# A change to a kernel

A Trainium2 kernel in raw Bass. Each change is traced through the code before it is run; then its result is given, and at the end why.

## The inputs

From the reference program:

~~~python
D_MODEL = 2048
BATCH = 1
SEQ = 256
DEPTH = 2
N_EVEN = (DEPTH + 1) // 2
N_ODD = DEPTH // 2
RMS_EPS = 1e-6
HG_HEADS = 8
HG_KDIM = 128
HG_VDIM = D_MODEL // 2 // HG_HEADS
HG_CHUNK = 64
HG_K_TOTAL = HG_HEADS * HG_KDIM
HG_V_TOTAL = HG_HEADS * HG_VDIM
SB_HEADS = 8
SB_HEAD_DIM = D_MODEL // 2 // SB_HEADS
SB_BLOCK = 128
SB_TOTAL = SB_HEADS * SB_HEAD_DIM
AB_SIZES = (HG_K_TOTAL, HG_K_TOTAL, HG_V_TOTAL, HG_V_TOTAL, SB_TOTAL, SB_TOTAL, SB_TOTAL)
AB_IN_DIM = sum(AB_SIZES)
AB_SPLITS = tuple(int(v) for v in np.cumsum(AB_SIZES)[:-1])
MIX_WIDTH = HG_V_TOTAL + SB_TOTAL
POOL_WINDOWS = (2, 4, 8, 16)
N_POOL_GROUPS = len(POOL_WINDOWS)
POOL_GROUP = D_MODEL // N_POOL_GROUPS
FFN_HIDDEN = -(-8 * D_MODEL // (3 * 256)) * 256
kernel_name = 'hgrn2_stickbreak_pool_hybrid'
_drawn_inputs = setup_inputs
def setup_inputs(seed: int = 0) -> dict:
    key = jax.random.key(seed)
    ks = jax.random.split(key, 14)
    f32 = jnp.float32
    nrm = lambda k, shape, fan_in: jax.random.normal(k, shape, f32) * (fan_in ** -0.5)
    return {
        'x': jax.random.normal(ks[0], (BATCH, SEQ, D_MODEL), f32),
        'mix_norm': 1.0 + 0.02 * jax.random.normal(ks[1], (DEPTH, D_MODEL), f32),
        'ffn_norm': 1.0 + 0.02 * jax.random.normal(ks[2], (DEPTH, D_MODEL), f32),
        'final_norm': 1.0 + 0.02 * jax.random.normal(ks[3], (D_MODEL,), f32),
        'ab_w_in': nrm(ks[4], (N_EVEN, D_MODEL, AB_IN_DIM), D_MODEL),
        'lb_logits': 0.1 * jax.random.normal(ks[5], (N_EVEN + 1, HG_K_TOTAL), f32),
        'hg_out_norm': 1.0 + 0.02 * jax.random.normal(ks[6], (N_EVEN, HG_VDIM), f32),
        'ab_w_out': nrm(ks[7], (N_EVEN, MIX_WIDTH, D_MODEL), MIX_WIDTH),
        'pool_w': nrm(ks[8], (N_ODD, N_POOL_GROUPS, POOL_GROUP, POOL_GROUP), POOL_GROUP),
        'pool_scale': 1.0 + 0.02 * jax.random.normal(ks[9], (N_ODD, D_MODEL), f32),
        'ffn_w_gate': nrm(ks[10], (DEPTH, D_MODEL, FFN_HIDDEN), D_MODEL),
        'ffn_w_up': nrm(ks[11], (DEPTH, D_MODEL, FFN_HIDDEN), D_MODEL),
        'ffn_w_down': nrm(ks[12], (DEPTH, FFN_HIDDEN, D_MODEL), FFN_HIDDEN),
    }
def setup_inputs(seed=0):
    import zlib
    import numpy as np
    out = dict(_drawn_inputs(seed))
    spreads = {}
    factors = {'mix_norm': 2.741,
     'ffn_norm': 3.272,
     'final_norm': 2.939,
     'lb_logits': 8.0,
     'hg_out_norm': 6.301,
     'pool_scale': 4.78}
    for name, (base, spread) in spreads.items():
        noise = np.random.default_rng([zlib.crc32(name.encode()), seed]).standard_normal(out[name].shape)
        drawn = base * np.exp(spread * noise) if base else spread * noise
        out[name] = __import__('jax').numpy.asarray(drawn.astype(out[name].dtype))
    for name, factor in factors.items():
        out[name] = (out[name] * factor).astype(out[name].dtype)
    return out
~~~

## The kernel

This version passes the check below. Parts that the changes do not touch are left out, as marked.

~~~python
from contextlib import ExitStack, contextmanager
from dataclasses import dataclass
import concourse.bass as bass
from concourse import mybir
F32 = mybir.dt.float32
F32R = mybir.dt.float32r
U32 = mybir.dt.uint32
ALU = mybir.AluOpType
ACT = mybir.ActivationFunctionType
AX = mybir.AxisListType
P = 128
TOKENS = 256
D = 2048
DT = D // P
FFN = 5632
HEADS = 8
PAIRS = HEADS // 2
EPS = 1e-6
RING = 4
AHEAD = 3
COLS = 256
DEPTH = 8
SLOT = DEPTH * COLS
QA, FA, IA, GA, QB, KB, VB = (1024 * n for n in range(7))
UNITS = (3, 2, 2, 2, 2)
WIDE = 512
WINDOWS = (2, 4, 8, 16)
GROUPS = len(WINDOWS)
SPILL = 16
HG_LINKS = 30
LEVELS = 7
S_V, J_V = (0, 12), (0, 5)
S_QK, J_QK = (4, 8, 16, 20), (1, 3, 6, 8)
HG_SLOTS, HG_JOBS = 8, 4
S_HG, J_HG = 24, 10
X_HG = 2 * PAIRS
S_OUTB, J_OUTB = S_HG + HG_SLOTS * PAIRS, J_HG + HG_JOBS * PAIRS
S_OUTA, J_OUTA = S_OUTB + 8, J_OUTB + 4
UNIT_ALL = sum(UNITS)
BLOCK, BLOCK_SUMS = 6, 4
FFN_SLOTS = 12 * UNIT_ALL + 6 * len(UNITS)
FFN_JOBS = 6 + 5 * len(UNITS)
S_FFN0, J_FFN0 = S_OUTA + 8, J_OUTA + 4
S_POOL, J_POOL = S_FFN0 + FFN_SLOTS, J_FFN0 + FFN_JOBS
S_FFN1, J_FFN1 = S_POOL + GROUPS, J_POOL + GROUPS
SLOTS, JOBS = S_FFN1 + FFN_SLOTS, J_FFN1 + FFN_JOBS
T_OUT, T_H0 = 0, 4
T_POOL = T_H0 + UNIT_ALL
T_MIX = T_POOL + 4
T_H1 = T_MIX + 4
T_HIDDEN = (T_H0, T_H1)
N_MIX0, N_FFN0, N_MIX1, N_FFN1, N_FINAL = range(5)
V_MIX, V_FFN, V_LB, V_HGN, V_ALL = 0, 32, 64, 80, 81
# ... lines 54 to 68 left out
    def first(self):
        return self.a == 1
    @property
    def homes(self):
        return (1, 0) if self.first else (0, 1)
    @property
    def final(self):
        return self.a + 2 == UNIT_ALL
PAIR_DOWN = ((0, 0), (1, 0), (0, 1), (1, 1), (2, 0), (2, 1), (3, 0), (3, 1))
AFTER = {4: 0, 5: 1, 6: 2}
# ... lines 79 to 95 left out
LAYERS = (ffn_groups(S_FFN0, J_FFN0, 0), ffn_groups(S_FFN1, J_FFN1, 1))
assert LAYERS[0][-1].down[-1][0] + 1 == S_POOL and LAYERS[1][-1].down[-1][0] + 1 == SLOTS
assert LAYERS[0][-1].j_down + 4 == J_POOL and LAYERS[1][-1].j_down + 4 == JOBS
BLOCK_OF = {k + i: (k, i) for groups in LAYERS for g in groups for k in g.blocks for i in range(BLOCK)}
def block_index(s0):
    return [k for groups in LAYERS for g in groups for k in g.blocks].index(s0)
def range_of(s0):
    return block_index(s0) % 2
# ... lines 104 to 108 left out
def places():
    free = [(s % RING, s + 1) for s in range(S_FFN0 - RING, S_FFN0)]
    laps, out, s = [S_FFN0 // RING] * RING, {}, S_FFN0
    def take():
        at, lo = free.pop(0)
        laps[at] += 1
        return Place(at, lo, laps[at])
    while s < SLOTS:
        if s in BLOCK_OF:
            out[s] = b11, b12, b22, b21 = [take() for _ in range(4)]
            free += [(b22.at, s + 3), (b11.at, s + (5 if range_of(s) == 0 else 4)), (b12.at, s + 5), (b21.at, s + 6)]
            s += BLOCK
        else:
            out[s] = [take()]
            free.append((out[s][0].at, s + 1))
            s += 1
    return out
PLACES = places()
SOURCE = (0, 0, 2, 0, 1, 3)
def split_at(t):
    return t % RING if t < S_FFN0 else (t - S_FFN0) % AHEAD
def split_free(t):
    return t + 1 - (AHEAD if t >= S_FFN0 + AHEAD else RING)
assert S_FFN0 % RING == 0
SUM_FOR = {1: 1, 3: 3, 4: 2, 5: 4}
STORES = ((0, 3 * WIDE, D), (2 * WIDE, 3 * WIDE, D))
class Count:
    def __init__(self, base, stride=0, i=0):
        self.base, self.stride, self.i = base, stride, i
    def __add__(self, k):
        return Count(self.base + k, self.stride, self.i)
    def times(self, k):
        return Count(self.base * k, self.stride * k, self.i)
    def lap(self):
        return Count(self.base // RING, self.stride // RING, self.i)
    @property
    def place(self):
        assert self.stride % RING == 0
        return self.base % RING
    @property
    def parity(self):
        assert self.stride % 2 == 0
        return self.base % 2
    @property
    def value(self):
        return self.base + self.i * self.stride if self.stride else self.base
def need(eng, semaphore, count):
    v = count.value if isinstance(count, Count) else count
    if not (isinstance(v, int) and v <= 0):
        eng.wait_ge(semaphore, v)
class Chain:
    def __init__(self, eng, sem):
        self.eng, self.sem, self.base, self.n, self.used = eng, sem, 0, 0, 0
    def link(self, ins):
        ins.then_inc(self.sem, 1)
        self.n += 1
    def settle(self):
        self.eng.wait_ge(self.sem, self.base + self.n)
    @contextmanager
    def loop(self, first, end, per):
        start = self.base + self.n
        with self.eng.Fori(first, end) as i:
            self.base, self.n = i * per + (start - first * per), 0
            yield i
            assert self.n == per, f"{self.n} links in a loop's body"
        self.base, self.n = start + (end - first) * per, 0
def one(tile):
    v = tile.value if isinstance(tile, Count) else tile
    return slice(v, v + 1) if isinstance(v, int) else bass.ds(v, 1)
def both(tile):
    v = tile.value
    return slice(v, v + 2) if isinstance(v, int) else bass.ds(v, 2)
def tiles_of(p):
    return both(p.times(2))
def trunk(nc, x, mix_norm, ffn_norm, final_norm, ab_w_in, lb_logits, hg_out_norm, ab_w_out,
          pool_w, pool_scale, w_gate, w_up, w_down, out):
    with ExitStack() as ctx:
        def sb(name, shape, dt=F32):
            return ctx.enter_context(nc.sbuf_tensor(name, shape, dt))
        def sem(name):
            return ctx.enter_context(nc.semaphore(name))
        def semaphores(name, n):
            return [sem(f"{name}{i}") for i in range(n)]
        raw = sb("raw", [P, RING, SLOT])
        hi = sb("hi", [P, RING, SLOT], F32R)
        lo = sb("lo", [P, RING, SLOT], F32R)
        xn = sb("xn", [P, 2, D])
        act = sb("act", [P, DT, 2, TOKENS], F32R)
        mid = sb("mid", [P, DT, 2, TOKENS], F32R)
        ident = sb("ident", [P, P])
        ones = sb("ones", [P, P])
        ones_r = sb("ones_r", [P, P], F32R)
        vecs = sb("vecs", [P, V_ALL + 1])
        eps = vecs[:, V_ALL:V_ALL + 1]
        rows_in = sb("rows_in", [P, 2 * P])
        vrows = rows_in[:, 0:P]
        squares = rows_in[:].bitcast(mybir.dt.bfloat16)
        small = sb("small", [P, 38])
        lbs = small[:, 0:16].rearrange("p (n k) -> p n k", n=2)
        norms = small[:, 16:26].rearrange("p (n h) -> p n h", n=5)
        rows = norms[:, N_MIX0, :]
        ssq = small[:, 26:34].rearrange("p (h m) -> p h m", h=2)
        z_scale = small[:, 34:38].rearrange("p (n h) -> p n h", n=2)
        work = sb("work", [P, 7376])
        rstd = work[:, 6416:6672]
        rstd2 = rstd.unsqueeze(1).to_broadcast((P, 2, TOKENS))
        cross = work[:, 5904:6416].rearrange("p (c t) -> p c t", c=2)
        tri = work[:, 6672:6928].rearrange("p (c t) -> p c t", c=2)
        lmask = work[:, 6928:7376].rearrange("p (l j) -> p l j", l=LEVELS)
        def pair(a):
            return work[:, a:a + 512].rearrange("p (c t) -> p c t", c=2)
        q, k, vT = pair(0), pair(512), pair(1024)
        values = work[:, 1024:2048].rearrange("p (h s v) -> p h s v", h=4, s=2)
        vnat = work[:, 1536:2048].rearrange("p (h s v) -> p h s v", h=2, s=2)
        att = work[:, 2048:2816].rearrange("p (h b t) -> p h b t", h=2, b=3)
        att_sb = work[:, 2048:2816].rearrange("p (h t) -> p h t", h=2)
        att_own = work[:, 2048:2560].rearrange("p (g t) -> p g t", g=4)
        att_cross = work[:, 2560:2816].rearrange("p (h t) -> p h t", h=2)
# ... lines 227 to 240 left out
        def sums_view(a):
            return a.rearrange("p (u d h t) -> p u d h t", u=2, d=4, h=2)
        mid_sums = mid[:, 8:16, :, :].rearrange("p k c t -> p (k c t)")
        sums = [[sums_view(mid_sums[:, 2048 * c:2048 * (c + 1)]) for c in range(2)],
                [sums_view(a[:, AHEAD, :]) for a in (hi, lo)]]
        def kept_view(a):
            return work[:, a:a + 1024].rearrange("p (d h t) -> p d h t", d=4, h=2)
        x_kept = [[[kept_view(3072), kept_view(4096)], [kept_view(5120), kept_view(6144)]],
                  [[kept_view(2048), kept_view(3072)], [kept_view(4096), kept_view(5120)]]]
        window = work[:, 5120:6656].rearrange("p (g t) -> p g t", g=GROUPS)
        across = work[:, 3072:5120]
        window_hi = hi[:, AHEAD, 0:GROUPS * 3 * P].rearrange("p (g t) -> p g t", g=GROUPS)
        window_lo = lo[:, AHEAD, 0:GROUPS * P].rearrange("p (g t) -> p g t", g=GROUPS)
        z_halves = [mid[:, 4 * n:4 * n + 4, :, :].rearrange("p k c t -> p (k c t)")
                    .rearrange("p (c h d) -> p c h d", c=2, h=2) for n in range(2)]
        main = ctx.enter_context(nc.psum_tensor("main", [P, 4, 512], F32))
        aux = ctx.enter_context(nc.psum_tensor("aux", [P, 4, 512], F32))
        def start_bank(n):
            tensor, at = ((aux, 0), (aux, 1), (aux, 2), (aux, 3), (main, 2), (main, 3), (aux, 0), (aux, 1))[n]
            return tensor[:, at, :].rearrange("p (c t) -> p c t", c=2)
        def bank(job):
            return main[:, 2 * job.parity:2 * job.parity + 2, :]
        bank_a, bank_b = main[:, 0:2, :], main[:, 2:4, :]
        bank_x, bank_q5, bank_q3, bank_q4 = (aux[:, n, :] for n in range(4))
        bank_q6, bank_p7 = main[:, 0, :], main[:, 1, :]
        x_loaded, raw_loaded = semaphores("x_loaded", 4), semaphores("raw_loaded", RING)
        out_scaled = semaphores("out_scaled", 5)
        last_half = sem("last_half")
        last_added = sem("last_added")
        ident_made = sem("ident_made")
        ones_made = sem("ones_made")
        pads_made = sem("pads_made")
        hi_ready = sem("hi_ready")
        cross_ready = sem("cross_ready")
        row_sq = sem("row_sq")
        row_rms = sem("row_rms")
        vec_T = sem("vec_T")
        vecs_ready = sem("vecs_ready")
        lb_diff = sem("lb_diff")
        lb_ready = sem("lb_ready")
# ... lines 281 to 333 left out
        sq_done = sem("sq_done")
        row_sum = sem("row_sum")
# ... lines 336 to 355 left out
        def _(sp):
            x_rows = x[0].rearrange("(h p) d -> p h d", p=P)
            def load_x(c):
                sp.dma_start(xn[:, :, WIDE * c:WIDE * (c + 1)], x_rows[:, :, WIDE * c:WIDE * (c + 1)]
                             ).then_inc(x_loaded[c], 16)
            def load(s, src, depth):
                need(sp, lo_ready, s + (1 - RING))
                size = depth * src.shape[-1]
                dst = raw[:, s.place, 0:size].rearrange("p (k c) -> p k c", k=depth)
                sp.dma_start(dst, src).then_inc(raw_loaded[s.place], 16)
            def block_rows(w, row, depth, col):
                return w[row:row + depth * P, bass.ds(col, COLS)].rearrange("(k p) c -> p k c", p=P)
            def wide_rows(w, row, col, depth=4):
                return w[row:row + depth * P, col:col + WIDE].rearrange("(k p) c -> p k c", p=P)
            def first_half(a):
                return raw[:, 0, 1024 * a:1024 * (a + 1)].rearrange("p (k c) -> p k c", k=2)
# ... lines 372 to 399 left out
            def place(p, src):
                sp.wait_ge(lo_ready, p.free)
                sp.dma_start(raw[:, p.at, :].rearrange("p (k c) -> p k c", k=4), src).then_inc(raw_loaded[p.at], 16)
            def gate_block(layer, g, k):
                for p, (row, u) in zip(PLACES[g.blocks[k]], ((0, 0), (0, 1), (1, 1), (1, 0))):
                    place(p, wide_rows(w_gate[layer], WIDE * (2 * k + row), WIDE * (g.a + u)))
            def unit(w, s, u):
                for k in range(4):
                    place(PLACES[s + k][0], wide_rows(w, WIDE * k, WIDE * u))
# ... lines 409 to 432 left out
            for h in range(2):
                for n in range(2):
                    a, b = STORES[h][n:n + 2]
                    sp.wait_ge(out_scaled[2 * h + n], 1)
                    sp.dma_start(out[0, h * P:(h + 1) * P, a:b], xn[:, h, a:b]).then_inc(out_stored, 16)
            sp.wait_ge(out_stored, 5 * 16)
        @block.gpsimd
# ... lines 440 to 497 left out
        def _(sc):
            def copy(out_, in_):
                return nc.scalar.copy(out_, in_)
            def split(s):
                need(sc, raw_loaded[s.place], (s.lap() + 1).times(16))
                need(sc, slot_used, s + (1 - RING))
                copy(hi[:, s.place, :], raw[:, s.place, :]).then_inc(hi_ready, 1)
            def prepare(t):
                if t in BLOCK_OF:
                    s0, i = BLOCK_OF[t]
                    p = PLACES[s0][SOURCE[i]]
                    if i in SUM_FOR:
                        sc.wait_ge(sum_made, BLOCK_SUMS * block_index(s0) + SUM_FOR[i])
                    else:
                        sc.wait_ge(raw_loaded[p.at], 16 * p.lap)
                else:
                    p = PLACES[t][0]
                    sc.wait_ge(raw_loaded[p.at], 16 * p.lap)
                sc.wait_ge(slot_used, split_free(t))
                copy(hi[:, split_at(t), :], raw[:, p.at, :]).then_inc(hi_ready, 1)
            def take_cross(s, job):
                need(sc, slot_used, s + 1)
                need(sc, job_emptied, job)
                copy(cross, bank(job)[:, :, TOKENS:]).then_inc(cross_ready, 1)
            def sigmoid(out_, in_, scale=1.0):
                return nc.scalar.activation(out_, in_, ACT.Sigmoid, scale=scale)
            def root(out_, in_, scale):
                return nc.scalar.activation(out_, in_, ACT.Sqrt, bias=eps, scale=scale)
# ... lines 526 to 534 left out
            def h_hi_of(c, tiles=range(4)):
                sc.wait_ge(x_T, c + 1)
                for d in tiles:
                    nc.scalar.mul(act[:, 4 * c + d, 0, :], start_bank(2 * c + d // 2)[:, d % 2, :],
                                  vecs[:, V_MIX + 4 * c + d:V_MIX + 4 * c + d + 1]).then_inc(h_hi, 1)
            h_hi_of(0, (0, 1))
            sc.wait_ge(raw_first, 16)
            copy(hi[:, 0, 0:1024], raw[:, 0, 0:1024]).then_inc(hi_first, 1)
            h_hi_of(0, (2, 3))
            sc.wait_ge(raw_loaded[0], 16)
            copy(hi[:, 0, 1024:], raw[:, 0, 1024:]).then_inc(hi_ready, 1)
            h_hi_of(1)
            split(Count(1))
# ... lines 548 to 554 left out
            for h in range(2):
# ... lines 556 to 558 left out
                else:
                    sc.wait_ge(row_sq, 1)
                nc.scalar.activation(junk, xn[:, h, :], ACT.Square, accum_out=rows[:, h:h + 1]).then_inc(row_sq, 1)
                split(Count(5 + h))
            sc.wait_ge(ident_made, 1)
# ... lines 564 to 612 left out
            def hg_last(p, j):
# ... lines 614 to 616 left out
                if j == 1:
                    need(sc, hg_pv, p + 1)
                    nc.scalar.activation(xl[0], aux[:, 0, :].rearrange("p (h t) -> p h t", h=2),
                                         ACT.Square).then_inc(hg_sq, 1)
                    need(sc, hg_sq, p + 1)
                    copy(mid[:, 6:8, 0, :], xl[0]).then_inc(sq_hi, 1)
# ... lines 623 to 635 left out
            def take_hi(k, dst, gain, o=None):
                sc.wait_ge(turned, k + 1)
                if gain is None:
                    o = aux[:, 2:4, :] if o is None else o
                    copy(dst, o.rearrange("p b (d t) -> p (b d) t", t=TOKENS)).then_inc(turn_hi, 1)
                    return
                for d in range(4):
                    ins = nc.scalar.mul(dst[:, d, :], aux[:, 2 + d // 2, (d % 2) * TOKENS:(d % 2 + 1) * TOKENS],
                                        vecs[:, gain + d:gain + d + 1])
                ins.then_inc(turn_hi, 1)
            def take_hidden(layer, u, u_local, o=None):
                take_hi(T_HIDDEN[layer] + u, mid[:, 4 * u_local:4 * u_local + 4, 0, :], None, o)
            def take_x(k, m, gain):
                take_hi(k, act[:, 4 * m:4 * m + 4, 0, :], gain + 4 * m)
            def square(norm, m):
                for h in range(2):
                    need(sc, sq_done, 8 * (norm - 1) + 2 * m + h)
                    nc.scalar.activation(squares, xn[:, h, WIDE * m:WIDE * (m + 1)], ACT.Square,
                                         accum_out=ssq[:, h, m:m + 1]).then_inc(sq_done, 1)
            def row_root(norm):
                sc.wait_ge(row_sum, norm)
                root(norms[:, norm, :], norms[:, norm, :], 1.0 / D).then_inc(row_rms, 1)
            def keep_x(k, m, gain, layer):
                sc.wait_ge(turned, k + 1)
                kept = x_kept[layer][m // 2][m % 2]
                for d in range(4):
                    ins = nc.scalar.mul(kept[:, d].rearrange("p h t -> p (h t)"),
                                        aux[:, 2 + d // 2, (d % 2) * TOKENS:(d % 2 + 1) * TOKENS],
                                        vecs[:, gain + 4 * m + d:gain + 4 * m + d + 1])
                ins.then_inc(x_copied, 1)
                sc.wait_ge(x_copied, 4 * layer + m + 1)
                copy(act[:, 4 * m:4 * m + 4, 0, :], kept.rearrange("p d h t -> p d (h t)")).then_inc(turn_hi, 1)
            def sums_hi(layer, k):
                sc.wait_ge(a_sums, 2 * layer + k + 1)
                for u in range(2):
                    ins = copy(sums[k][0][:, u].rearrange("p d h t -> p (d h t)"),
                               x_kept[layer][k][u].rearrange("p d h t -> p (d h t)"))
                ins.then_inc(a_hi, 1)
# ... lines 674 to 688 left out
            def squash(out_, in_, norm, h, used):
                need(sc, sig_used, used)
                sigmoid(out_, in_, norms[:, norm, h:h + 1]).then_inc(gate_sig, 1)
            def unit_out(s, bank_, norm, used):
                sc.wait_ge(slot_used, s + 1)
                for h in range(2):
                    squash(sig[:, h, :], bank_[:, h, :], norm, h, used)
            def keep_up(s, g, norm):
                sc.wait_ge(slot_used, s + 1)
                sc.wait_ge(turned, T_HIDDEN[g.layer] + g.a)
                for h in range(2):
                    ins = nc.scalar.mul(g_of[:, 0, h, :], bank_b[:, h, :], norms[:, norm, h:h + 1])
                ins.then_inc(up_kept, 1)
# ... lines 702 to 718 left out
            for layer, groups in enumerate(LAYERS):
# ... lines 720 to 734 left out
                def squash_gates(g, b):
                    used = 3 * g.pair
                    if b == 0:
                        sc.wait_ge(gate_ready, 4 * g.pair + 1)
                        squash(sig[:, 0, :], c11, norm, 0, used)
                    if b == 1:
                        sc.wait_ge(gate_ready, 4 * g.pair + 2)
                        squash(sig[:, 0, :], sig[:, 1, :], norm, 1, used + 1)
                    if b == 2:
                        for h in range(2):
                            sc.wait_ge(gate_ready, 4 * g.pair + 3 + h)
                            squash(sig[:, h, :], g_of[:, 1, h, :], norm, h, used + 2)
                for g in groups:
# ... lines 748 to 756 left out
                    for i in range(BLOCK):
                        prepare(g.blocks[0] + i + AHEAD)
                        if g.first and i == 2:
                            take_hidden(layer, g.a - 1, 0, bank_b)
                    for b in range(4):
                        s = g.ups[0] + b
# ... lines 763 to 778 left out
                    for s, _ in g.early:
                        prepare(s + AHEAD)
                    for n, (s, m, i) in enumerate(g.down):
                        if s + AHEAD < SLOTS:
                            prepare(s + AHEAD)
                        if n == 0:
                            take_hidden(layer, g.a + 1, g.homes[1])
                        if g.final and layer == 0 and n in AFTER:
                            take_x(T_POOL + AFTER[n], AFTER[n], V_MIX + DT)
                        if g.final and layer == 0 and n == 6:
                            sc.wait_ge(windows_made, 2 * GROUPS)
                            copy(window_hi, window).then_inc(window_split, 1)
                        if g.final and i == 1 and not (layer == 1 and m == 3):
                            sc.wait_ge(job_emptied, g.j_down + m + 1)
                            square((N_MIX1, N_FINAL)[layer], m)
            for h in range(2):
                sc.wait_ge(last_added, h + 1)
                sc.wait_ge(sq_done, 8 * (N_FINAL - 1) + 6 + h)
                nc.scalar.activation(squares, xn[:, h, 3 * WIDE:], ACT.Square,
                                     accum_out=ssq[:, h, 3:4]).then_inc(sq_done, 1)
                sc.wait_ge(row_sum, N_FINAL + h)
                root(norms[:, N_FINAL, h:h + 1], norms[:, N_FINAL, h:h + 1], 1.0 / D).then_inc(row_rms, 1)
            sc.wait_ge(row_rstd, N_FINAL + 2)
            sc.wait_ge(x_gained, 3)
            nc.scalar.mul(xn[:, 1, 0:2 * WIDE], xn[:, 1, 0:2 * WIDE],
                          norms[:, N_FINAL, 1:2]).then_inc(out_scaled[4], 1)
            sc.wait_ge(out_scaled[4], 1)
            sc.dma_start(out[0, P:2 * P, 0:2 * WIDE], xn[:, 1, 0:2 * WIDE]).then_inc(out_stored, 16)
        @block.vector
        def _(ve):
            V = nc.vector
            chain = Chain(ve, dve_chain)
            def mul(out_, a, b):
                return V.tensor_tensor(out_, a, b, ALU.mult)
            def split(s):
                need(ve, hi_ready, s + 1)
                V.tensor_tensor(lo[:, s.place, :], raw[:, s.place, :], hi[:, s.place, :].bitcast(F32),
                                ALU.subtract).then_inc(lo_ready, 1)
            def prepare(t):
                ve.wait_ge(hi_ready, t + 1)
                s0, i = BLOCK_OF.get(t, (t, 0))
                at = [p.at for p in PLACES[s0]]
                src = raw[:, at[SOURCE[i]], :]
                V.tensor_tensor(lo[:, split_at(t), :], src, hi[:, split_at(t), :].bitcast(F32), ALU.subtract
                                ).then_inc(lo_ready, 1)
                if t not in BLOCK_OF:
                    return
                def add(a, b):
                    V.tensor_tensor(raw[:, at[a], :], raw[:, at[a], :], raw[:, at[b], :], ALU.add
                                    ).then_inc(sum_made, 1)
                def loaded(n):
                    ve.wait_ge(raw_loaded[at[n]], 16 * PLACES[s0][n].lap)
                if i == 0:
                    loaded(1)
                    add(0, 1)
                    loaded(2)
                    add(1, 2)
                if i == 1:
                    add(0, 2)
                if i == (3 if range_of(s0) == 0 else 2):
                    loaded(3)
                    ve.wait_ge(sum_made, BLOCK_SUMS * block_index(s0) + 3)
                    add(3, 0)
            def empty(out_, s, job, crosses):
                need(ve, cross_ready, crosses + 1)
                V.tensor_tensor(out_, bank(job)[:, :, 0:TOKENS], cross, ALU.add).then_inc(job_emptied, 1)
            def divide(a, job):
                need(ve, job_emptied, job + 1)
                mul(a, a, rstd2).then_inc(divided, 1)
            def add_residual(s, bank_, m):
                need(ve, slot_used, s + 1)
                xs = xn[:, :, WIDE * m:WIDE * (m + 1)]
                V.tensor_tensor(xs, xs, bank_, ALU.add).then_inc(job_emptied, 1)
            def h_lo(c, tiles=range(4)):
                for d in tiles:
                    ve.wait_ge(h_hi, 4 * c + 2 * (d // 2) + 2)
                    V.scalar_tensor_tensor(act[:, 4 * c + d, 1, :], start_bank(2 * c + d // 2)[:, d % 2, :],
                                           vecs[:, V_MIX + 4 * c + d:V_MIX + 4 * c + d + 1],
                                           act[:, 4 * c + d, 0, :].bitcast(F32), ALU.mult, ALU.subtract
                                           ).then_inc(h_ready, 1)
# ... lines 859 to 904 left out
            def keep_values(dst, s, job, width):
                need(ve, slot_used, s + 1)
                for n in range(2):
                    ins = V.tensor_scalar(dst[:, :, n, :],
                                          bank(job)[:, n, 0:width].rearrange("p (h v) -> p h v", v=P),
                                          rows[:, n:n + 1], None, ALU.mult)
                    if n == 0:
                        chain.link(ins)
                ins.then_inc(job_emptied, 1)
# ... lines 914 to 942 left out
            def halves(a, lv):
                return a.rearrange("p h (n two j) -> p (h n) two j", two=2, j=1 << lv)
            def level(p, lv):
                h, n = 1 << lv, TOKENS >> lv
                X, Q, K, A, B = (halves(a, lv) for a in (xl[lv % 2], q, k, pre, suf))
# ... lines 948 to 959 left out
            def keep_level(lv):
                h = 1 << lv
                o = att_own.rearrange("p g (n two j) -> p g n two j", two=2, j=h)[:, :, :, 1, :]
                m = lmask[:, lv:lv + 1, :].rearrange("p a (n j) -> p a n j", j=h).to_broadcast((P, 4, 64 // h, h))
                d = aux[:, 1 + lv % 2, 0:4 * 64].rearrange("p (g n j) -> p g n j", g=4, j=h)
                V.copy_predicated(o, m.bitcast(U32), d).then_inc(level_kept, 1)
            def hg_own(p, j):
                s, job = p.times(HG_SLOTS) + (S_HG + j), p.times(HG_JOBS) + (J_HG + j // 2)
                if j == 1:
# ... lines 969 to 979 left out
                    chain.settle()
                    V.tensor_scalar(k, pre, -1.0, 1.0, ALU.mult, ALU.add).then_inc(f_ready, 1)
                elif j == 3:
                    empty(xl[1], s, job, p.times(3) + (X_HG + 1))
# ... lines 984 to 1073 left out
            def take_hidden(layer, u, u_local, o=None):
                take_lo(T_HIDDEN[layer] + u, mid[:, 4 * u_local:4 * u_local + 4, :, :], None, o)
            def take_x(k, m, gain):
                take_lo(k, act[:, 4 * m:4 * m + 4, :, :], gain + 4 * m)
            def sum_rows(norm):
                ve.wait_ge(sq_done, 8 * norm)
                V.tensor_reduce(norms[:, norm, :], ssq[:], AX.X, ALU.add).then_inc(row_sum, 1)
            def invert(norm):
                ve.wait_ge(row_rms, norm + 1)
                V.reciprocal(norms[:, norm, :], norms[:, norm, :]).then_inc(row_rstd, 1)
            def keep_x(k, m, layer):
                ve.wait_ge(turn_hi, k + 1)
                kept = x_kept[layer][m // 2][m % 2]
                V.tensor_tensor(act[:, 4 * m:4 * m + 4, 1, :], kept.rearrange("p d h t -> p d (h t)"),
                                act[:, 4 * m:4 * m + 4, 0, :].bitcast(F32), ALU.subtract).then_inc(turn_taken, 1)
            def sums_of(layer, k):
                (a11, a21), (a12, a22) = [[x_kept[layer][k][u][:, :, h, :] for h in range(2)] for u in range(2)]
                def minus(out_, a, b):
                    return V.tensor_tensor(out_, a, b, ALU.subtract)
                ve.wait_ge(turn_taken, (T_OUT, T_MIX)[layer] + 2 * k + 2)
                chain.link(minus(a22, a21, a22))
                chain.settle()
                chain.link(minus(a21, a11, a21))
                chain.settle()
                chain.link(minus(a11, a11, a22))
                chain.settle()
                minus(a12, a12, a11).then_inc(a_sums, 1)
            def sums_lo(layer, k):
                ve.wait_ge(a_hi, 2 * layer + k + 1)
                for u in range(2):
                    hi_, lo_ = (sums[k][c][:, u].rearrange("p d h t -> p (d h t)") for c in range(2))
                    ins = V.tensor_tensor(lo_, x_kept[layer][k][u].rearrange("p d h t -> p (d h t)"),
                                          hi_.bitcast(F32), ALU.subtract)
                    if u == 0:
                        chain.link(ins)
                ins.then_inc(a_ready, 1)
            def scaled(out_, in_, norm, h, by):
                return V.scalar_tensor_tensor(out_, in_, norms[:, norm, h:h + 1], by, ALU.mult, ALU.mult)
            def gate_out(layer, u, slot_of, norm, k):
                ve.wait_ge(turned, k)
                for h in range(2):
                    ve.wait_ge(gate_sig, 2 * (UNIT_ALL * layer + u) + h + 1)
                    ins = scaled(g_of[:, slot_of, h, :], bank_a[:, h, :], norm, h, sig[:, h, :])
                    if h == 0:
                        chain.link(ins)
                ins.then_inc(job_emptied, 1)
            def up_out(s, slot_of, norm):
                need(ve, slot_used, s + 1)
                chain.settle()
                for h in range(2):
                    ins = scaled(g_of[:, slot_of, h, :], bank_b[:, h, :], norm, h, g_of[:, slot_of, h, :])
                    if h == 0:
                        chain.link(ins)
                ins.then_inc(job_emptied, 1)
            def keep_z(g):
                s = Count(S_POOL + g)
                need(ve, slot_used, s + 1)
                need(ve, mix_done, g - 1)
                for h in range(2):
                    ins = V.scalar_tensor_tensor(zt[g % 2][:, h, :], (bank_a, bank_b)[g % 2][:, h, :],
                                                 norms[:, N_MIX1, h:h + 1], across[:, WIDE * g:WIDE * (g + 1)],
                                                 ALU.mult, ALU.mult)
                    if h == 0:
                        chain.link(ins)
                ins.then_inc(job_emptied, 1)
            def split_z(g):
                ve.wait_ge(z_hi, g + 1)
                Z = z_halves[g % 2]
                V.tensor_tensor(Z[:, 1], zt[g % 2], Z[:, 0].bitcast(F32), ALU.subtract).then_inc(z_lo, 1)
            def mix_in(g):
                ve.wait_ge(mix_done, g + 1)
                xs = xn[:, :, WIDE * g:WIDE * (g + 1)]
                V.tensor_tensor(xs, xs, aux[:, 0:2, :], ALU.add).then_inc(x_mixed, 1)
            for j in range(8):
                if j == 0:
# ... lines 1149 to 1168 left out
            def start_of_layer(layer, b, norm):
# ... lines 1170 to 1174 left out
                else:
                    if b == 0:
                        keep_x(T_MIX + 2, 2, 1)
                        mix_in(GROUPS - 1)
                    if b == 1:
                        keep_x(T_MIX + 3, 3, 1)
# ... lines 1181 to 1183 left out
                        sums_of(1, 0)
                    if b == 1:
                        sums_lo(1, 0)
                if b == 1 + layer:
                    sums_of(layer, 1)
                if b == 2 + layer:
                    sums_lo(layer, 1)
            for layer, groups in enumerate(LAYERS):
                norm = (N_FFN0, N_FFN1)[layer]
                if layer == 1:
                    ve.wait_ge(scale_loaded, 16)
                    for g in range(GROUPS):
                        if g > 0:
                            keep_z(g)
                            prepare(S_POOL + g + AHEAD)
                            split_z(g)
                            if g > 1:
                                keep_x(T_MIX + g - 2, g - 2, 1)
                            mix_in(g - 1)
                        else:
                            sum_rows(N_MIX1)
                            invert(N_MIX1)
                            ve.wait_ge(row_rstd, N_MIX1 + 1)
                            keep_z(g)
                            prepare(S_POOL + g + AHEAD)
                            split_z(g)
                            take_x(T_POOL + 3, 3, V_MIX + DT)
                def combine(g, b):
                    c21, e = sig[:, 1, :], g_of[:, 1, 1, :]
                    u0 = 2 * (UNIT_ALL * layer + g.a)
                    if b == 0:
                        ve.wait_ge(slot_used, g.x + 2)
                        V.tensor_tensor(c11, bank_x, c11, ALU.add).then_inc(gate_ready, 1)
                        chain.settle()
                        V.tensor_tensor(c21, bank_q4, e, ALU.subtract).then_inc(gate_ready, 1)
                        V.tensor_tensor(g_of[:, 1, 0, :], g_of[:, 1, 0, :], bank_q3, ALU.add).then_inc(gate_ready, 1)
                        V.tensor_tensor(e, bank_q5, e, ALU.add).then_inc(gate_ready, 1)
                        ve.wait_ge(gate_sig, u0 + 1)
                        scaled(sig[:, 0, :], c11, norm, 0, sig[:, 0, :]).then_inc(gates_out, 1)
# ... lines 1223 to 1237 left out
                for g in groups:
# ... lines 1239 to 1266 left out
                    for b in range(4):
# ... lines 1268 to 1273 left out
                        if b == 2:
                            take_hidden(layer, g.a, g.homes[0])
                    for m, (s, _) in enumerate(g.early):
                        add_residual(Count(s), (bank_a, bank_b)[m % 2], m)
                        prepare(s + AHEAD)
                    for n, (s, m, i) in enumerate(g.down):
                        if i == 1 and s + 1 < SLOTS:
                            add_residual(Count(s), (bank_a, bank_b)[m % 2], m)
                        if s + AHEAD < SLOTS:
                            prepare(s + AHEAD)
# ... lines 1284 to 1290 left out
                                            ALU.subtract).then_inc(window_split, 1)
                        if g.final and layer == 1 and n in AFTER:
                            m = AFTER[n] + 1
                            ve.wait_ge(final_loaded, 16)
                            ve.wait_ge(sq_done, 8 * (N_FINAL - 1) + 2 * m)
                            for h in range(2):
                                xs = xn[:, h, WIDE * (m - 1):WIDE * m]
                                ins = mul(xs, xs, across[:, WIDE * (m - 1):WIDE * m])
                                if h == 0:
                                    chain.link(ins)
                            ins.then_inc(x_gained, 1)
            ve.wait_ge(x_gained, 3)
            for h in range(2):
                row = norms[:, N_FINAL, h:h + 1]
                xs = xn[:, h, 3 * WIDE:]
                ve.wait_ge(last_half, h + 1)
                ins = V.tensor_tensor(xs, xs, bank_b[:, h, :], ALU.add)
                ins.then_inc(last_added, 1)
                ve.wait_ge(sq_done, 8 * (N_FINAL - 1) + 7 + h)
                V.tensor_reduce(row, ssq[:, h:h + 1, :], AX.X, ALU.add).then_inc(row_sum, 1)
                ve.wait_ge(row_rms, N_FINAL + 1 + h)
                V.reciprocal(row, row).then_inc(row_rstd, 1)
                ve.wait_ge(row_rstd, N_FINAL + 1 + h)
                chain.settle()
                a, b = STORES[h][0:2]
                V.tensor_scalar(xn[:, h, a:b], xn[:, h, a:b], row, None, ALU.mult).then_inc(out_scaled[2 * h], 1)
                V.scalar_tensor_tensor(xs, xs, row, across[:, 3 * WIDE:],
                                       ALU.mult, ALU.mult).then_inc(out_scaled[2 * h + 1], 1)
        @block.tensor
        def _(pe):
            mm = nc.tensor.matmul
            def slot(s, job, rhs, k0, depth, first, last):
                if first:
                    need(pe, job_emptied, job + (-1))
                need(pe, lo_ready, s + 1)
                for c in range(2):
                    for n in range(depth):
                        at = n * COLS + c * P
                        mm(bank(job)[:, c, :], hi[:, s.place, at:at + P], rhs[:, k0 + n, :, :],
                           start=(first and n == 0), stop=False)
                        ins = mm(bank(job)[:, c, TOKENS:], lo[:, s.place, at:at + P], rhs[:, k0 + n, 0, :],
                                 start=False, stop=(last and n == depth - 1))
                ins.then_inc(slot_used, 1)
            def turn(out_, in_):
                return nc.tensor.transpose(out_, in_, ident[:])
            def turn_x(c):
                pe.wait_ge(x_loaded[c], 16)
                for d in range(4):
                    for h in range(2):
                        ins = turn(start_bank(2 * c + d // 2)[:, d % 2, h * P:(h + 1) * P],
                                   xn[:, h, (4 * c + d) * P:(4 * c + d + 1) * P])
                ins.then_inc(x_T, 1)
            def weigh(o, v0, v1, a00, a01, a11):
                mm(o[:, 0:P], v0, a00, start=True, stop=False)
                mm(o[:, P:2 * P], v0, a01, start=False, stop=False)
                return mm(o[:, P:2 * P], v1, a11, start=False, stop=True)
            def sb_after(s):
# ... lines 1348 to 1386 left out
            def wide_job(s, job, lhs, k0, first, last):
                if first:
                    need(pe, job_emptied, job - 1)
                wide(s, bank(Count(job)), lhs, k0, first, last)
            def product(s, o, a, first, last):
                pe.wait_ge(hi_ready, s + 1)
                at = split_at(s)
                for c in range(2):
                    for n in range(4):
                        mm(o, a[c][:, n, :], hi[:, at, n * WIDE:(n + 1) * WIDE],
                           start=(first and c == 0 and n == 0), stop=False)
                pe.wait_ge(lo_ready, s + 1)
                for n in range(4):
                    ins = mm(o, a[0][:, n, :], lo[:, at, n * WIDE:(n + 1) * WIDE], start=False,
                             stop=(last and n == 3))
                ins.then_inc(slot_used, 1)
            def first_part(tiles, w, c):
                for n in tiles:
                    for h in range(2):
                        ins = mm(bank_a[:, h, :], act[:, n, c, h * P:(h + 1) * P], w[:, 0, n * WIDE:(n + 1) * WIDE],
                                 start=(n == 0 and c == 0 and w is hi), stop=False)
                return ins
# ... lines 1409 to 1430 left out
            for v in range(2):
                for c in range(4):
                    s = S_V[v] + c
                    if s == 0:
# ... lines 1435 to 1450 left out
                        pe.wait_ge(lo_ready, 1)
                        first_part((2, 3), lo, 0).then_inc(slot_used, 1)
                        pe.wait_ge(vecs_ready, 2)
                        turn_x(2)
# ... lines 1455 to 1470 left out
            def level(p, lv):
# ... lines 1472 to 1475 left out
                X = xl[lv % 2]
# ... lines 1477 to 1538 left out
            def turn_wide(k, src, o=None):
                need(pe, turn_taken, k)
                for d in range(4):
                    for h in range(2):
                        at = (d % 2) * TOKENS + h * P
                        ins = turn((aux[:, 2:4, :] if o is None else o)[:, d // 2, at:at + P],
                                   src[:, h, d * P:(d + 1) * P])
                ins.then_inc(turned, 1)
            def turn_hidden(layer, u, slot_of, o=None):
                turn_wide(T_HIDDEN[layer] + u, g_of[:, slot_of], o)
            def turn_xn(k, m):
                turn_wide(k, xn[:, :, WIDE * m:WIDE * (m + 1)])
            def mix(g):
# ... lines 1552 to 1555 left out
                Z = z_halves[g % 2]
# ... lines 1557 to 1572 left out
            def a_tiles(r, h):
                return [act[:, 4 * r:4 * r + 4, c, h * P:(h + 1) * P] for c in range(2)]
            def sum_tiles(k, u, h):
                return [sums[k][c][:, u, :, h, :] for c in range(2)]
            def gate_block(g, k):
                s, start, end = g.blocks[k], k == 0, k == 1
                product(s, bank_x, a_tiles(2 * k, 0), start, end)
                product(s + 1, bank_q5, sum_tiles(k, 1, 1), start, end)
                product(s + 2, bank_q3, sum_tiles(k, 1, 0), start, end)
                if k == 0 and g.first:
                    pe.wait_ge(job_emptied, g.job + 2)
                    turn_hidden(g.layer, g.a - 1, 1, bank_b)
                product(s + 3, bank_q6, sum_tiles(k, 0, 0), start, end)
                product(s + 4, bank_p7, sum_tiles(k, 0, 1), start, end)
                product(s + 5, bank_q4, a_tiles(2 * k + 1, 1), start, end)
            def start_of_layer(layer, b):
                if layer == 0 and b == 0:
                    pe.wait_ge(job_emptied, J_FFN0)
                    turn_xn(T_OUT + 3, 3)
                if layer == 1 and b == 0:
                    pe.wait_ge(x_mixed, GROUPS - 1)
                    turn_xn(T_MIX + 2, 2)
                    mix(GROUPS - 1)
                if layer == 1 and b == 1:
                    pe.wait_ge(x_mixed, GROUPS)
                    turn_xn(T_MIX + 3, 3)
            for layer, groups in enumerate(LAYERS):
# ... lines 1600 to 1612 left out
                for g in groups:
# ... lines 1614 to 1631 left out
                    for b in range(4):
                        wide(g.ups[0] + b, bank_b, act, 4 * b, b == 0, b == 3)
                    pe.wait_ge(a_ready, 2 * layer + 2)
                    gate_block(g, 1)
# ... lines 1636 to 1641 left out
                    for b in range(4):
                        wide(g.ups[1] + b, bank_b, act, 4 * b, b == 0, b == 3)
                        if b == 2:
                            pe.wait_ge(sig_used, 3 * g.pair + 2)
                            turn_hidden(layer, g.a, 0)
                    for m, (s, job) in enumerate(g.early):
                        if m == 0:
                            pe.wait_ge(gate_ready, 4 * g.pair + 2)
                        else:
                            pe.wait_ge(job_emptied, job - 1)
                        wide(s, (bank_a, bank_b)[m % 2], mid, 0, True, True)
                    for n, (s, m, i) in enumerate(g.down):
                        if s + 2 >= SLOTS:
                            continue
                        pe.wait_ge(turn_taken, T_HIDDEN[layer] + g.a + i + 1)
                        if i == 0:
                            pe.wait_ge(job_emptied, g.j_down + m - 1)
                        wide(s, (bank_a, bank_b)[m % 2], mid, 4 * g.homes[i], i == 0, i == 1)
                        if n == 0:
                            pe.wait_ge(job_emptied, g.j_down)
                            turn_hidden(layer, g.a + 1, 1)
                        if g.final and layer == 0 and n in AFTER:
                            pe.wait_ge(job_emptied, g.j_down + AFTER[n] + 1)
                            turn_xn(T_POOL + AFTER[n], AFTER[n])
            final = LAYERS[1][-1]
            pe.wait_ge(job_emptied, JOBS - 2)
            for h in range(2):
                for s, m, i in final.down[-2:]:
                    at = split_at(s)
                    pe.wait_ge(hi_ready, s + 1)
                    pe.wait_ge(lo_ready, s + 1)
                    for n in range(4):
                        w_hi, w_lo = (a[:, at, n * WIDE:(n + 1) * WIDE] for a in (hi, lo))
                        t_hi, t_lo = (mid[:, 4 * i + n, c, h * P:(h + 1) * P] for c in range(2))
                        mm(bank_b[:, h, :], t_hi, w_hi, start=(i == 0 and n == 0), stop=False)
                        mm(bank_b[:, h, :], t_lo, w_hi, start=False, stop=False)
                        ins = mm(bank_b[:, h, :], t_hi, w_lo, start=False, stop=(i == 1 and n == 3))
                ins.then_inc(last_half, 1)
_INS = ["x", "mix_norm", "ffn_norm", "final_norm", "ab_w_in", "lb_logits", "hg_out_norm", "ab_w_out",
        "pool_w", "pool_scale", "ffn_w_gate", "ffn_w_up", "ffn_w_down"]
def kernel(**inputs):
    import numpy as np
    from concourse import bacc
    from concourse.bass_utils import run_bass_kernel_spmd
    nc = bacc.Bacc("TRN2", target_bir_lowering=False, num_devices=1)
    arrays, args = {}, []
    for name in _INS:
        a = np.ascontiguousarray(inputs[name])
        arrays[f"in_{name}"] = a
        args.append(nc.dram_tensor(f"in_{name}", a.shape, mybir.dt.from_np(a.dtype), kind="ExternalInput").ap())
    args.append(nc.dram_tensor("out_0", (1, TOKENS, D), F32, kind="ExternalOutput").ap())
    trunk(nc, *args)
    return run_bass_kernel_spmd(nc, [arrays], core_ids=[0]).results[0]["out_0"]
~~~

## The check

Each version is built for the chip and then run in the instruction-level simulator with its race detector on. The run must end, and the outputs must be finite and agree with the reference within bounds. A version can fail by a data race, a semaphore race, a deadlock, NaN or inf, wrong values, a read of memory that it has not written, or a refusal by the build. The simulator fills memory that was never written with NaN and refuses most reads of bytes that still belong to an earlier tile.

## Change 1, to the kernel above

~~~diff
--- before.py
+++ after.py
@@ -131,6 +131,7 @@
     return t + 1 - (AHEAD if t >= S_FFN0 + AHEAD else RING)
 assert S_FFN0 % RING == 0
 SUM_FOR = {1: 1, 3: 3, 4: 2, 5: 4}
+LAST = ((0, 3 * WIDE, D), (1, 3 * WIDE, 3 * WIDE + COLS), (1, 3 * WIDE + COLS, D))
 STORES = ((0, 3 * WIDE, D), (2 * WIDE, 3 * WIDE, D))
 class Count:
     def __init__(self, base, stride=0, i=0):
@@ -208,6 +209,7 @@
         norms = small[:, 16:26].rearrange("p (n h) -> p n h", n=5)
         rows = norms[:, N_MIX0, :]
         ssq = small[:, 26:34].rearrange("p (h m) -> p h m", h=2)
+        last_ssq = [ssq[:, 0, :], small[:, 30:35]]
         z_scale = small[:, 34:38].rearrange("p (n h) -> p n h", n=2)
         work = sb("work", [P, 7376])
         rstd = work[:, 6416:6672]
@@ -791,11 +793,13 @@
                         if g.final and i == 1 and not (layer == 1 and m == 3):
                             sc.wait_ge(job_emptied, g.j_down + m + 1)
                             square((N_MIX1, N_FINAL)[layer], m)
-            for h in range(2):
-                sc.wait_ge(last_added, h + 1)
-                sc.wait_ge(sq_done, 8 * (N_FINAL - 1) + 6 + h)
-                nc.scalar.activation(squares, xn[:, h, 3 * WIDE:], ACT.Square,
-                                     accum_out=ssq[:, h, 3:4]).then_inc(sq_done, 1)
+            for n, (h, a, b) in enumerate(LAST):
+                sc.wait_ge(last_added, n + 1)
+                sc.wait_ge(sq_done, 8 * (N_FINAL - 1) + 6 + n)
+                nc.scalar.activation(squares[:, 0:b - a], xn[:, h, a:b], ACT.Square,
+                                     accum_out=last_ssq[h][:, 3 + n // 2:4 + n // 2]).then_inc(sq_done, 1)
+                if n == 1:
+                    continue
                 sc.wait_ge(row_sum, N_FINAL + h)
                 root(norms[:, N_FINAL, h:h + 1], norms[:, N_FINAL, h:h + 1], 1.0 / D).then_inc(row_rms, 1)
             sc.wait_ge(row_rstd, N_FINAL + 2)
@@ -1196,10 +1200,10 @@
                         if g > 0:
                             keep_z(g)
                             prepare(S_POOL + g + AHEAD)
+                            mix_in(g - 1)
                             split_z(g)
                             if g > 1:
                                 keep_x(T_MIX + g - 2, g - 2, 1)
-                            mix_in(g - 1)
                         else:
                             sum_rows(N_MIX1)
                             invert(N_MIX1)
@@ -1303,11 +1307,13 @@
             for h in range(2):
                 row = norms[:, N_FINAL, h:h + 1]
                 xs = xn[:, h, 3 * WIDE:]
-                ve.wait_ge(last_half, h + 1)
-                ins = V.tensor_tensor(xs, xs, bank_b[:, h, :], ALU.add)
-                ins.then_inc(last_added, 1)
-                ve.wait_ge(sq_done, 8 * (N_FINAL - 1) + 7 + h)
-                V.tensor_reduce(row, ssq[:, h:h + 1, :], AX.X, ALU.add).then_inc(row_sum, 1)
+                for n, (half, a, b) in enumerate(LAST):
+                    if half == h:
+                        ve.wait_ge(last_half, n + 1)
+                        V.tensor_tensor(xn[:, h, a:b], xn[:, h, a:b], bank_b[:, h, a - 3 * WIDE:b - 3 * WIDE],
+                                        ALU.add).then_inc(last_added, 1)
+                ve.wait_ge(sq_done, 8 * (N_FINAL - 1) + 7 + 2 * h)
+                V.tensor_reduce(row, last_ssq[h], AX.X, ALU.add).then_inc(row_sum, 1)
                 ve.wait_ge(row_rms, N_FINAL + 1 + h)
                 V.reciprocal(row, row).then_inc(row_rstd, 1)
                 ve.wait_ge(row_rstd, N_FINAL + 1 + h)
@@ -1665,17 +1671,18 @@
                             turn_xn(T_POOL + AFTER[n], AFTER[n])
             final = LAYERS[1][-1]
             pe.wait_ge(job_emptied, JOBS - 2)
-            for h in range(2):
+            for h, a, b in LAST:
+                a, b = a - 3 * WIDE, b - 3 * WIDE
                 for s, m, i in final.down[-2:]:
                     at = split_at(s)
                     pe.wait_ge(hi_ready, s + 1)
                     pe.wait_ge(lo_ready, s + 1)
                     for n in range(4):
-                        w_hi, w_lo = (a[:, at, n * WIDE:(n + 1) * WIDE] for a in (hi, lo))
+                        w_hi, w_lo = (w[:, at, n * WIDE + a:n * WIDE + b] for w in (hi, lo))
                         t_hi, t_lo = (mid[:, 4 * i + n, c, h * P:(h + 1) * P] for c in range(2))
-                        mm(bank_b[:, h, :], t_hi, w_hi, start=(i == 0 and n == 0), stop=False)
-                        mm(bank_b[:, h, :], t_lo, w_hi, start=False, stop=False)
-                        ins = mm(bank_b[:, h, :], t_hi, w_lo, start=False, stop=(i == 1 and n == 3))
+                        mm(bank_b[:, h, a:b], t_hi, w_hi, start=(i == 0 and n == 0), stop=False)
+                        mm(bank_b[:, h, a:b], t_lo, w_hi, start=False, stop=False)
+                        ins = mm(bank_b[:, h, a:b], t_hi, w_lo, start=False, stop=(i == 1 and n == 3))
                 ins.then_inc(last_half, 1)
 _INS = ["x", "mix_norm", "ffn_norm", "final_norm", "ab_w_in", "lb_logits", "hg_out_norm", "ab_w_out",
         "pool_w", "pool_scale", "ffn_w_gate", "ffn_w_up", "ffn_w_down"]
~~~

### Trace

1. The diff, hunk by hunk.
- Hunk 1 adds `LAST`: (0, 1536, 2048), (1, 1536, 1792), (1, 1792, 2048).
- Hunk 2 adds `last_ssq`: `small[:, 26:30]` and `small[:, 30:35]`; column 34 is also `z_scale[:, 0, 0]`.
- Hunk 3 (ScalarE): three Squares instead of two; `last_added`, `sq_done`, `row_sum`, `row_rms`.
- Hunk 4 (VectorE): `mix_in(g - 1)` moves ahead of `split_z(g)` and `keep_x`; `mix_done`, `z_lo`, `turn_taken`, `aux[:, 0:2]`.
- Hunk 5 (VectorE): three residual adds out of `bank_b`; `last_half`, `last_added`, `sq_done`, reduce over `last_ssq[h]`.
- Hunk 6 (TensorE): three accumulation groups into `bank_b[:, h, a:b]`; `last_half` now ends at 3.

2. Banks of hunk 6. `bank_b = main[:, 2:4, :]`, and each row of `main` is 512 fp32, which is 2 KiB, one bank. So `bank_b[:, 0, :]` is the third bank of `main` and `bank_b[:, 1, :]` the fourth. After `a, b = a - 3 * WIDE, b - 3 * WIDE` the groups write:
- group 0: third bank, columns 0:512;
- group 1: fourth bank, columns 0:256;
- group 2: fourth bank, columns 256:512.
The stationary `t_hi` and `t_lo` have P columns, so each output covers all 128 partitions, all four quadrants. Each group is 2 slots × 4 × 3 = 24 matmuls, with `last_half` raised on the last one. The moving slice `n * WIDE + a:n * WIDE + b` ends at 1536 + 512 = 2048 = SLOT, in bounds.

3. Do the written-bits survive two groups in one bank? Group 2's first matmul has `start=(i == 0 and n == 0)`. The Trainium skill, "PSUM — Partial Sum Buffer", states that such a matmul clears the bits of the whole bank but not the data. The Trainium skill, "TensorE: Matmul & The Clock Gate", states that matmuls start and end in program order, so group 1's 24 matmuls precede it, and no later matmul adds onto columns 0:256. Group 1's sums stay intact on this count.

4. Semaphore counts at the end, with N_FINAL = 4, so 8 × 3 = 24. The three calls `square(N_FINAL, m)` for m = 0, 1, 2 bring `sq_done` from 24 to 30.
- ScalarE n = 0: waits `last_added` ≥ 1, `sq_done` ≥ 30, raises it to 31; waits `row_sum` ≥ 4, root.
- n = 1: `last_added` ≥ 2, `sq_done` ≥ 31, to 32; `continue`.
- n = 2: `last_added` ≥ 3, `sq_done` ≥ 32, to 33; waits `row_sum` ≥ 5, root.
- VectorE h = 0: add n = 0 on `last_half` ≥ 1; reduce on `sq_done` ≥ 24 + 7 = 31.
- h = 1: adds n = 1, 2 on `last_half` ≥ 2, 3; reduce on 24 + 7 + 2 = 33.
Every threshold is reached. ScalarE's root for h = 0 precedes n = 1, and VectorE's h = 1 adds follow its h = 0 reciprocal, which needs only that root, so the waits form no cycle. Each write to the shared `squares` waits for the previous Square's increment.

5. Columns of the accumulators. n = 0 writes `last_ssq[0][:, 3:4]`, column 29. n = 1 has n // 2 = 0 and writes `last_ssq[1][:, 3:4]`, column 33. n = 2 writes `[:, 4:5]`, column 34. The h = 1 reduce reads 30:35: columns 30 to 32 come from `square` through `ssq[:, 1, m]`, 33 and 34 from the new Squares, all complete at `sq_done` = 33. Column 34 is written before this read, inside `small`'s 38 columns. The reduce input is now 2-D, [P, 4] or [P, 5], into the [P, 1] `row` along `AX.X`, fp32 SBUF on VectorE. Does overwriting column 34 hurt `z_scale`? Its users are in lines left out; this is not decided here.

6. Is VectorE's read of the fourth bank ordered against group 2's writes? TensorE between group 1 and group 2 runs only `pe.wait_ge(hi_ready, s + 1)` and `pe.wait_ge(lo_ready, s + 1)` for the same two slots, both already met during group 0. It has no wait on `last_added` or on any other VectorE semaphore. Group 2 therefore issues straight after group 1.
VectorE's add n = 1 waits `ve.wait_ge(last_half, 2)`, raised by group 1's last matmul, then reads `bank_b[:, 1, 0:256]`. Its earlier waits for h = 0 (`sq_done` 31, `row_rms`, `row_rstd`, `chain.settle()`) lead back to group 0 only, through `last_added` = 1. None involves `last_half` ≥ 3; that wait comes one instruction later, before add n = 2.
So the read is not ordered after group 2, and group 2 is not ordered after the read. The columns are disjoint, but both touch the fourth bank on all quadrants. The PSUM page cited in step 3 states that two engines on one bank and quadrant collide even at different columns, and that guards must go by bank and not by address. Before the change each h had a whole bank, read only after its single group had ended. The missing edge is a property of the program, whether or not VectorE's h = 0 chain happens to outlast group 2. This is an unordered TensorE write and VectorE read of one PSUM bank.

7. Add n = 0 reads the third bank while groups 1 and 2 write the fourth: separate banks. In SBUF, add n = 2 writes `xn[:, 1, 1792:2048]` while Square n = 1 reads 1536:1792, disjoint bytes. The final `scalar_tensor_tensor` on `xs` waits `row_rstd`, which follows `sq_done` = 33 through the reduce and the root.

8. Hunk 4, trips g = 1, 2, 3. `mix_in(g - 1)` waits `mix_done` ≥ g, that is for `mix(g - 1)`, which uses `z_halves[(g - 1) % 2]`; its low half comes from `split_z(g - 1)` in the previous trip. Could TensorE need `split_z(g)` or `keep_x(T_MIX + g - 2)` before raising `mix_done` to g? The printed `turn_wide` waits `turn_taken` ≥ k; for k = T_MIX + g - 2 that is supplied by the previous trip's `keep_x` or by `take_x(T_POOL + 3)`. A cycle needs `turn_xn(T_MIX + g - 1)` or a wait on `z_lo` ≥ g + 1 ahead of `mix(g - 1)`; that turn reads the `xn` columns which `mix_in(g - 1)` itself completes. The body of `mix` and TensorE's pool loop are left out, so the order cannot be confirmed. The moved add writes `xn` columns 512(g − 1):512g; its new neighbours `prepare` and `split_z` touch `lo`, `raw`, `hi`, `zt` and `mid`.

9. Weighing. Counts, indices and first writes in the tail close (steps 2 to 5, 7). A deadlock in hunk 4 would come earlier, but no printed line shows one, and the `z_scale` alias is open in the same way. The fault that the printed lines do show is step 6: the add of `bank_b[:, 1, 0:256]` is unordered against group 2's matmuls into the same bank. The forecast is a failure by PSUM bank conflict; a pass would need the detector to judge by bytes or by actual overlap in time.

Verdict before the run: it fails with a data race (chance of passing: 14 in 100).

### Result

The version failed with a data race.

~~~text
PsumBankConflict: PSUM bank conflict (core 0): DVE READ(main) and the earlier PE WRITE(main) both use PSUM bank 3, partitions 0-31, and nothing orders them: the earlier instruction is PE instruction #9042 and engine DVE is only synchronized with PE instructions through #9018.
Prior Instruction I-14352 :  PE Matmult out=[dt.float32@main_set+1792:[[2048, 128], [1, 256]]] in=[dt.float32r@lo_set+1792:[[8192, 128], [1, 256]], dt.float32r@mid_set+3712:[[8192, 128], [1, 128]]] start_tensor_calc=False stop_tensor_calc=True tile_size=(128, 128) tile_position=(0, 0)  update:S[last_half]++1
Current Instruction I-4737 : DVE TensorTensor wait:S[last_half]>=2 out=[dt.float32@xn_set+3584:[[4096, 128], [1, 256]]] in=[dt.float32@xn_set+3584:[[4096, 128], [1, 256]], dt.float32@main_set+1536:[[2048, 128], [1, 256]]] op=AluOpType.add  update:S[last_added]++1
~~~

## Trying a fix

Step 6 found this. PE #9042 (I-14352) ends group 2 at `main_set+1792`; DVE I-4737 reads `main_set+1536` after `last_half` 2, synchronized only through #9018, 24 matmuls earlier. Group 2 needs another bank: `bank_q3`, drained before `turn_taken` covers the last hidden turn.

~~~diff
--- before.py
+++ after.py
@@ -266,4 +266,5 @@
         bank_x, bank_q5, bank_q3, bank_q4 = (aux[:, n, :] for n in range(4))
         bank_q6, bank_p7 = main[:, 0, :], main[:, 1, :]
+        last_banks = (bank_b[:, 0, :], bank_b[:, 1, 0:COLS], bank_q3[:, 0:COLS])
         x_loaded, raw_loaded = semaphores("x_loaded", 4), semaphores("raw_loaded", RING)
         out_scaled = semaphores("out_scaled", 5)
@@ -1311,5 +1312,5 @@
                     if half == h:
                         ve.wait_ge(last_half, n + 1)
-                        V.tensor_tensor(xn[:, h, a:b], xn[:, h, a:b], bank_b[:, h, a - 3 * WIDE:b - 3 * WIDE],
+                        V.tensor_tensor(xn[:, h, a:b], xn[:, h, a:b], last_banks[n],
                                         ALU.add).then_inc(last_added, 1)
                 ve.wait_ge(sq_done, 8 * (N_FINAL - 1) + 7 + 2 * h)
@@ -1672,5 +1673,5 @@
             final = LAYERS[1][-1]
             pe.wait_ge(job_emptied, JOBS - 2)
-            for h, a, b in LAST:
+            for (h, a, b), o in zip(LAST, last_banks):
                 a, b = a - 3 * WIDE, b - 3 * WIDE
                 for s, m, i in final.down[-2:]:
@@ -1681,7 +1682,7 @@
                         w_hi, w_lo = (w[:, at, n * WIDE + a:n * WIDE + b] for w in (hi, lo))
                         t_hi, t_lo = (mid[:, 4 * i + n, c, h * P:(h + 1) * P] for c in range(2))
-                        mm(bank_b[:, h, a:b], t_hi, w_hi, start=(i == 0 and n == 0), stop=False)
-                        mm(bank_b[:, h, a:b], t_lo, w_hi, start=False, stop=False)
-                        ins = mm(bank_b[:, h, a:b], t_hi, w_lo, start=False, stop=(i == 1 and n == 3))
+                        mm(o, t_hi, w_hi, start=(i == 0 and n == 0), stop=False)
+                        mm(o, t_lo, w_hi, start=False, stop=False)
+                        ins = mm(o, t_hi, w_lo, start=False, stop=(i == 1 and n == 3))
                 ins.then_inc(last_half, 1)
 _INS = ["x", "mix_norm", "ffn_norm", "final_norm", "ab_w_in", "lb_logits", "hg_out_norm", "ab_w_out",
~~~

Group 2 and its add share `bank_q3`, so bank 3 is written by group 1 alone before its read. No count changes and no PSUM is added. The last turn's readers likely all precede the `turn_taken` wait already made for `i == 1`. The `z_scale` alias and the order of the moved `mix_in` rest on left-out lines; the printed turn and mix order suggests no cycle. A pass is likely. Chance of passing: 87 in 100.

The patched version passed the check.

The run confirms that nothing in the check objects once group 2 has its own bank; the patched version was not run on a chip. The patch cures the fault, adds no wait and gives up no overlap. "Written by group 1 alone" holds only for the tail: the m = 1 down jobs also write `bank_b`. That `bank_q3` is drained rests on the left-out `take_lo`. A wait on `last_added` ≥ 2 before group 2 would also do, at the cost of overlap. The moved `mix_in` was not tested alone.

## Why change 1 failed

The deciding rule is from the Trainium skill, "PSUM — Partial Sum Buffer": two engines on one bank × quadrant at the same time collide even at disjoint columns, so guards go by bank × quadrant, not by address. In the original kernel each h had one group per bank, and `ve.wait_ge(last_half, h + 1)` covered all of its matmuls.

On a chip the result would be at risk whenever the two overlap: that page reports a collision error and wrong read data (not run).

The trace in hindsight. The forecast was right. Step 6 decided it, with step 2's bank map. Step 6's words "any other VectorE semaphore" are wrong as written, since VectorE raises the `lo_ready` that TensorE waits on there, but those counts were met in group 0 and order nothing new. Step 5 (`z_scale` at column 34) and step 8 (the moved `mix_in(g - 1)`) rested on left-out lines and were left open. The failing run got past the moved `mix_in` to the final adds, and the patched version, which passed, keeps both it and `small[:, 30:35]`, so the check finds no fault in either. Step 9's doubt is settled too: for two engines in PSUM the detector judges by bank and quadrant and by synchronization, not by bytes.

To carry over. When a matmul output is split into column pieces so that an early piece can be read sooner, map each piece to its PSUM bank. Check that no later piece is written into a bank and quadrant that another engine may already be reading, even at different columns.
